# A change to a kernel

A Trainium2 kernel in raw Bass. Each change is traced through the code before it is run; then its result is given, and at the end why.

## The inputs

From the reference program:

~~~python
D_MODEL = 1024
BATCH = 1
SEQ = 1024
DEPTH = 2
DEC_BATCH = 8
DEC_SEQ = 8
PAST_LEN = 4096
PAGE_SIZE = 128
N_MIXERS = 2
N_ATT_LAYERS = (DEPTH + 1) // 2
N_SG_LAYERS = DEPTH // 2
HEAD_DIM = 128
N_HEADS = D_MODEL // HEAD_DIM
N_KV_HEADS = 2
GROUP = N_HEADS // N_KV_HEADS
IDX_HEADS = 4
IDX_DIM = 64
IDX_SCALE = (IDX_DIM ** -0.5) * (IDX_HEADS ** -0.5)
TOPK_MAX = 256
Q_BLOCK = 64
CHUNK = 128
SG_WIDTH = D_MODEL
SG_GROUPS = 8
SG_GROUP_DIM = SG_WIDTH // SG_GROUPS
D_FF = -(-8 * D_MODEL // (3 * 256)) * 256
ATT_SIZES = (N_HEADS * HEAD_DIM, N_KV_HEADS * HEAD_DIM, N_KV_HEADS * HEAD_DIM,
             IDX_HEADS * IDX_DIM, IDX_DIM, IDX_HEADS)
ATT_IN = sum(ATT_SIZES)
ATT_SPLITS = tuple(int(c) for c in np.cumsum(ATT_SIZES)[:-1])
EPS = 1e-6
kernel_name = "dsa_gmlp_hybrid_decode_step"
_drawn_inputs = setup_inputs
def setup_inputs(seed: int = 0) -> dict:
    key = jax.random.key(seed)
    ks = jax.random.split(key, 24)
    n_pages = PAST_LEN // PAGE_SIZE
    n_used = DEC_BATCH * n_pages
    n_pool = n_used + n_used // 4
    f32 = jnp.float32
    def nrm(k, shape, scale=1.0):
        return jax.random.normal(k, shape, f32) * scale
    perm = jax.random.permutation(ks[0], n_pool)
    page_table = perm[:n_used].reshape(DEC_BATCH, n_pages).astype(jnp.int32)
    return {
        "x_prompt": nrm(ks[1], (BATCH, SEQ, D_MODEL)),
        "x_sample": nrm(ks[2], (DEC_BATCH, DEC_SEQ, D_MODEL)),
        "cache_k": nrm(ks[3], (N_ATT_LAYERS, n_pool, PAGE_SIZE, N_KV_HEADS, HEAD_DIM)),
        "cache_v": nrm(ks[4], (N_ATT_LAYERS, n_pool, PAGE_SIZE, N_KV_HEADS, HEAD_DIM)),
        "cache_kidx": nrm(ks[5], (N_ATT_LAYERS, n_pool, PAGE_SIZE, IDX_DIM)),
        "page_table": page_table,
        "norm_mix": 1.0 + nrm(ks[6], (DEPTH, D_MODEL), 0.02),
        "norm_ffn": 1.0 + nrm(ks[7], (DEPTH, D_MODEL), 0.02),
        "att_w_in": nrm(ks[8], (N_ATT_LAYERS, D_MODEL, ATT_IN), D_MODEL ** -0.5),
        "att_q_norm": 1.0 + nrm(ks[9], (N_ATT_LAYERS, HEAD_DIM), 0.02),
        "att_k_norm": 1.0 + nrm(ks[10], (N_ATT_LAYERS, HEAD_DIM), 0.02),
        "att_w_out": nrm(ks[11], (N_ATT_LAYERS, N_HEADS * HEAD_DIM, D_MODEL), (N_HEADS * HEAD_DIM) ** -0.5),
        "sg_w_in": nrm(ks[12], (N_SG_LAYERS, D_MODEL, 2 * SG_WIDTH), D_MODEL ** -0.5),
        "sg_v_norm": 1.0 + nrm(ks[13], (N_SG_LAYERS, SG_WIDTH), 0.02),
        "sg_w_s": nrm(ks[14], (N_SG_LAYERS, SG_GROUPS, CHUNK, CHUNK), CHUNK ** -0.5),
        "sg_b_s": 1.0 + nrm(ks[15], (N_SG_LAYERS, SG_GROUPS, CHUNK), 0.1),
        "sg_w_out": nrm(ks[16], (N_SG_LAYERS, SG_WIDTH, D_MODEL), SG_WIDTH ** -0.5),
        "ffn_w_gu": nrm(ks[17], (DEPTH, D_MODEL, 2 * D_FF), D_MODEL ** -0.5),
        "ffn_w_down": nrm(ks[18], (DEPTH, D_FF, D_MODEL), D_FF ** -0.5),
    }
def setup_inputs(seed=0):
    import zlib
    import numpy as np
    out = dict(_drawn_inputs(seed))
    spreads = {}
    factors = {'norm_ffn': 2.799, 'att_q_norm': 8.0, 'sg_v_norm': 7.514, 'sg_b_s': 3.913}
    for name, (base, spread) in spreads.items():
        noise = np.random.default_rng([zlib.crc32(name.encode()), seed]).standard_normal(out[name].shape)
        drawn = base * np.exp(spread * noise) if base else spread * noise
        out[name] = __import__('jax').numpy.asarray(drawn.astype(out[name].dtype))
    for name, factor in factors.items():
        out[name] = (out[name] * factor).astype(out[name].dtype)
    return out
~~~

## The kernel

This version passes the check below. Parts that the changes do not touch are left out, as marked.

~~~python
from contextlib import ExitStack
import numpy as np
import concourse.bass as bass
from concourse import mybir
F32 = mybir.dt.float32
F32R = mybir.dt.float32r
BF16 = mybir.dt.bfloat16
I32 = mybir.dt.int32
ALU = mybir.AluOpType
ACT = mybir.ActivationFunctionType
AX = mybir.AxisListType
P = 128
D = 1024
KT = D // P
# ... lines 15 to 17 left out
TOK = SEQ + NS
# ... lines 19 to 33 left out
NC3 = len(CHUNKS)
NTT = SEQ // P + 1
QT, KTILE, VTILE, QITILE, KITILE = 0, 8, 10, 12, 14
NPROJ = 12
KIW = ID + IH
IDX_TILES = 3
SP_TILES = tuple(range(TOPK // P, SEQ // P))
SP_OFF = {i: sum((j + 1) * P for j in SP_TILES if j < i) for i in SP_TILES}
# ... lines 42 to 47 left out
LATE = 2
# ... lines 49 to 52 left out
class Scope:
# ... lines 54 to 62 left out
    def sb(self, name, shape, dtype=F32, side="left"):
        return self.ctx.enter_context(self.nc.sbuf_tensor(f"{self.name}_{name}", shape, dtype, side=side))
    def over(self, name, shape, dtype, offset):
        return self.nc.alloc_sbuf_tensor_at(f"{self.name}_{name}", shape, dtype, offset=offset)
    def ps(self, name, shape, dtype=F32):
        return self.ctx.enter_context(self.nc.psum_tensor(f"{self.name}_{name}", shape, dtype))
    def sem(self, name):
        s = self.ctx.enter_context(self.nc.semaphore(f"{self.name}_{name}"))
        self.sems.append(s)
        return s
# ... lines 73 to 81 left out
    def at(self, S, name, shape, dtype, slot, more=0):
        return S.over(name, shape, dtype, self.base + slot * self.SLOT + more)
# ... lines 84 to 90 left out
class Rstd:
    def __init__(self, S, sums, columns, width, name="", like=None, out=None):
        self.sums, self.width = sums, width
        if like is None:
            self.mean, self.root, self.y, self.a, self.r = (S.sb(name + n, [P, columns]) for n in
                                                            ("mean", "root", "rinv", "newton", "rstd"))
        else:
            self.mean, self.root, self.y, self.a = (v[:, out[1]] for v in (like.mean, like.root, like.y, like.a))
            self.r = out[0][:, out[1]]
        self.root_ready, self.link = S.sem(name + "root_ready"), S.sem(name + "rstd_link")
        self.READY = 6
    def scalar(self, nc, act):
        act.wait_ge(self.link, 1)
        nc.scalar.activation(self.root[:, :], self.mean[:, :], ACT.Sqrt).then_inc(self.root_ready, 1)
    def vector(self, nc, dve):
        self.begin(nc, dve)
        self.rest(nc, dve)
    def begin(self, nc, dve):
        nc.vector.tensor_scalar(self.mean[:, :], self.sums, 1.0 / self.width, EPS, ALU.mult, ALU.add).then_inc(self.link, 1)
    def rest(self, nc, dve):
        dve.wait_ge(self.root_ready, 1)
        nc.vector.reciprocal(self.y[:, :], self.root[:, :]).then_inc(self.link, 1)
        dve.wait_ge(self.link, 2)
        nc.vector.tensor_tensor(self.a[:, :], self.y[:, :], self.y[:, :], ALU.mult).then_inc(self.link, 1)
        dve.wait_ge(self.link, 3)
        nc.vector.tensor_tensor(self.a[:, :], self.a[:, :], self.mean[:, :], ALU.mult).then_inc(self.link, 1)
        dve.wait_ge(self.link, 4)
        nc.vector.tensor_scalar(self.a[:, :], self.a[:, :], -0.5, 1.5, ALU.mult, ALU.add).then_inc(self.link, 1)
        dve.wait_ge(self.link, 5)
        nc.vector.tensor_tensor(self.r[:, :], self.a[:, :], self.y[:, :], ALU.mult).then_inc(self.link, 1)
def column_sums(nc, out, squares, ones):
    for t in range(NTT):
# ... lines 123 to 128 stand in the diff
        last = nc.tensor.matmul(out[:, t * P:(t + 1) * P - skip], columns[:, t:t + 1].to_broadcast([P, P]),
                                ident[:, skip:P], start=True, stop=True)
    return last
def squares(norm, nc, act):
    for k in range(KT):
        if k >= 2:
            act.wait_ge(norm.sq_added, max(1, k - 2))
        nc.scalar.activation(norm.sq[k % 2], norm.x(k), ACT.Square).then_inc(norm.sq_ready, 1)
def add_squares(norm, nc, dve):
    dve.wait_ge(norm.sq_ready, 2)
    nc.vector.tensor_tensor(norm.acc, norm.sq[0], norm.sq[1], ALU.add).then_inc(norm.sq_added, 1)
    for k in range(2, KT):
        dve.wait_ge(norm.sq_ready, k + 1)
        dve.wait_ge(norm.sq_added, k - 1)
        nc.vector.tensor_tensor(norm.acc, norm.acc, norm.sq[k % 2], ALU.add).then_inc(norm.sq_added, 1)
class LateNorm:
    PIECES = ((0, 4, 0), (4, 8, 1), (8, NTT, 0))
    def __init__(self, S, x, gain, width, g, tmp, hi, lo, rows=None):
        self.x, self.gain, self.g, self.hi, self.lo = x, gain, g, hi, lo
        self.sq, self.acc = [tmp[:, 0, :], tmp[:, 1, :]], tmp[:, 2, :]
        self.rows = S.sb("rstd_rows", [P, TOK]) if rows is None else rows
        self.spread, self.sums = S.ps("spread", [P, 512]), S.ps("sums", [P, 512])
# ... lines 151 to 165 left out
        for i, (t0, t1, bank) in enumerate(self.PIECES):
# ... lines 167 to 174 left out
        for i, (t0, t1, bank) in enumerate(self.PIECES):
# ... lines 176 to 192 left out
    def __init__(self, T, W, name, tile, primed=True, ahead=2, columns=P):
        self.W, self.tile, self.primed, self.ahead, self.columns = W, tile, primed, ahead, columns
# ... lines 195 to 206 left out
def first_tile(nc, pe, W, banks, x_parts, x_ready, products, columns=P, made=0):
    for k in range(KT):
        if k >= made:
            pe.wait_ge(x_ready, k + 1 - made)
# ... lines 211 to 219 left out
HALF = KH * P
B11, T1, T2, B21, T3, B22, T4 = range(7)
# ... lines 222 to 224 left out
FRESH = (True, True, True, False, True, True, False)
# ... lines 226 to 231 stand in the diff
    def hi(self, i, k):
# ... lines 233 to 235 left out
DOWN = (B11, B21, T2, T3, T1, T4, B22)
# ... lines 237 to 246 left out
def ffn_operands(S, arena, ahead, later=True):
    tiles = {piece: ahead[:, n, :] for n, piece in enumerate(AHEAD)}
    if later:
        rest = arena.at(S, "x_later", [P, 14, TOK], F32R, 0)
        late = [(i, k) for i in (T3, B22, T4) for k in range(KH)] + [(T2, KH - 1), (B21, KH - 1)]
        tiles.update({piece: rest[:, n, :] for n, piece in enumerate(late)})
    return Operands(tiles)
# ... lines 254 to 259 left out
    for at, pieces in GATE_SLOTS.items():
# ... lines 261 to 268 left out
class Ahead:
    def __init__(self, S, xT, order, ahead, ops, gain, sq_acc, sq, saved):
        self.xT, self.order, self.ops, self.gain, self.sq_acc, self.sq, self.saved = xT, order, ops, gain, sq_acc, sq, saved
        self.steps, self.splits, self.takes, made = [], [], [], []
        for o in order:
            before, own = [p for p in made if p in ahead], (B11, o) if o < KH else (B21, o - KH)
            made = [(T1, o)] if o < KH else [(i, o - KH) for i in (T2, T3, T4)]
# ... lines 276 to 280 left out
        self.squared, self.added, self.scaled, self.hi_ready, self.lo_ready, self.made = (
            S.sem(n) for n in ("squared", "sq_added", "scaled", "op_hi", "op_lo", "op_sum"))
# ... lines 283 to 298 left out
    def scalar(self, nc, act, j, ready, count):
        before, own, _ = self.steps[j]
# ... lines 301 to 314 left out
    def take(self, nc, dve, i, k):
        first, second, far = (block_of(self.xT, n, k) for n in (T1, T3, B22))
        if i == T1:
            dve.wait_ge(self.lo_ready, self.split_count(B11, k))
            nc.vector.tensor_tensor(first, second, first, ALU.subtract).then_inc(self.made, 1)
        elif i == T2:
            dve.wait_ge(self.scaled, self.scaled_count(k + KH))
            dve.wait_ge(self.lo_ready, self.split_count(T1, k))
            nc.vector.tensor_tensor(first, far, first, ALU.subtract).then_inc(self.made, 1)
        elif i == T3:
            dve.wait_ge(self.made, self.take_count(T1, k))
            nc.vector.tensor_tensor(second, far, second, ALU.subtract).then_inc(self.made, 1)
        else:
            dve.wait_ge(self.made, self.take_count(T2, k))
            dve.wait_ge(self.lo_ready, self.split_count(B21, k))
            own = block_of(self.xT, T4, k)
            nc.vector.tensor_tensor(own, own, first, ALU.subtract).then_inc(self.made, 1)
    def vector(self, nc, dve, j):
        before, own, made = self.steps[j]
        for piece in before:
            self.low(nc, dve, *piece)
        if j:
            dve.wait_ge(self.squared, j + 1)
            if j >= 2:
                dve.wait_ge(self.added, j - 1)
            nc.vector.tensor_tensor(self.sq_acc, self.sq_acc, self.sq, ALU.add).then_inc(self.added, 1)
        self.low(nc, dve, *own)
        for piece in made:
            self.take(nc, dve, *piece)
# ... lines 344 to 360 stand in the diff
        def _(sp):
            def load(n):
                if n - 2 > 0:
                    sp.wait_ge(w_lo_ready, n - 2)
                weight_tile(sp, n, W.as_tile(n % 2), w_loaded[n % 2])
# ... lines 366 to 369 left out
            if back is not None:
                for n in range(KT):
                    sp.dma_start(xT[:, n, :], back[:, n, :]).then_inc(x_back[n], 16)
            for n in range(KT):
                sp.wait_ge(evacuated, NC3 * (n + 1))
                sp.dma_start(x_saved[:, n, :], xT[:, n, :]).then_inc(saved[n], 16)
# ... lines 376 to 401 left out
        def _(dve):
# ... lines 403 to 406 left out
            def drain(n):
                if back is not None:
                    dve.wait_ge(x_back[n], 16)
# ... lines 410 to 413 left out
            if source is not None:
                for k in range(made, KT):
                    dve.wait_ge(src_hi, k + 1 - made)
# ... lines 417 to 420 left out
            for n in range(2, KT):
                split(n)
                early.vector(nc, dve, n - 2)
                drain(n - 1)
            nxt.low(nc, dve)
# ... lines 426 to 433 stand in the diff
                if n == 0 and source is not None:
                    first_tile(nc, pe, W, banks, x_parts, src_lo, products, made=made)
# ... lines 436 to 438 left out
                for c, (a, w) in enumerate(CHUNKS):
                    if n >= 2:
                        pe.wait_ge(evacuated, NC3 * (n - 2) + c + 1)
                    for k in range(KT):
                        for j, (part, m) in enumerate(W.parts(n % 2)):
                            last = nc.tensor.matmul(banks[NC3 * (n % 2) + c][:, 0:w], part[:, k * P:(k + 1) * P],
# ... lines 445 to 453 stand in the diff
    LAST = FT - 1
# ... lines 455 to 457 left out
    OUTS = len(FOLDED_OUTS)
    SETS = len(sets)
    tiles = tuple(k + h for k in range(KH) for h in (0, KH))
    with Scope(nc, name) as S:
        ops = ffn_operands(S, arena, ahead)
        wh, wl = (arena.at(S, n, [P, 3, HALF], F32R, 14, 12 * HALF * i) for i, n in enumerate(("w_hi_more", "w_lo_more")))
        E, rows, both, g0 = (arena.at(S, n, [P, w], F32, 14, 24 * HALF + more) for n, w, more in (
            ("w_sum", HALF, 0), ("rows", TOK, 4 * HALF), ("t_u2", TOK, 4 * HALF + 4 * TOK), ("gate0", H2, 4 * HALF + 8 * TOK)))
        u4 = arena.at(S, "u4", [P, H2], F32, 34)
        more_sums = arena.at(S, "more_sums", [P, H2 + 2 * P], F32, 34)
# ... lines 468 to 474 stand in the diff
        stage_hi = [xT[:, t, 0:H2].bitcast(F32R) for t in STAGE_TILES + (0,)]
        stage_lo = [xT[:, t, H2:TOK].bitcast(F32R) for t in STAGE_TILES] + [xT[:, 1, 0:H2].bitcast(F32R)]
        acc = S.ps("acc", [P, 8 * 512])
# ... lines 478 to 484 stand in the diff
        xw_hi, xw_lo, t_made = S.sem("xw_hi"), S.sem("xw_lo"), S.sem("t_made")
        last_squared, last_scaled, summed, spread, rows_ready = (
            S.sem(n) for n in ("last_squared", "last_scaled", "summed", "spread", "rows_ready"))
# ... lines 488 to 502 left out
        d_copied, d_added, x_back, back_added = (S.sem(n) for n in ("d_copied", "d_added", "x_back", "back_added"))
# ... lines 504 to 537 left out
        def read_of(z, n):
            if z < OUTS:
                return (d_copied, len(COPIES) * z + COPIES.index(n) + 1) if n in COPIES else (d_added, len(ADDS) * z + ADDS.index(n) + 1)
            return d_added, len(ADDS) * OUTS + PRODUCTS * (z - OUTS) + n + 1
# ... lines 542 to 546 left out
        bank_of = lambda z, n: ((3 if z % 2 else 0), 1, 2)[{0: 0, 2: 0, 4: 0, 6: 0, 1: 1, 3: 2, 5: 2}[n]]
# ... lines 548 to 554 stand in the diff
            sq_acc, sq = arena.at(S, "sq_acc", [P, TOK], F32, 18), arena.at(S, "sq", [P, TOK], F32, 19)
            early = Ahead(S, xT, [o for o in tiles if o != KT - 1], GATE_AHEAD, gate_operands(S, arena, next_low), next_gain,
                          sq_acc[:, :], sq[:, :], saved)
        block = S.block()
        @block.sync
        def _(sp):
            def load_set(n):
# ... lines 562 to 565 left out
            def store_act(n):
                sp.wait_ge(act_ready, 2 * n + 2)
                sp.dma_start(a_kept[n, :, 0:H2], a0).then_inc(act_stored, 16)
                sp.dma_start(a_kept[n, :, H2:TOK], a1).then_inc(act_stored, 16)
            def store_last():
                sp.wait_ge(act_ready, 2 * LAST + 2)
                sp.dma_start(a_kept[LAST, :, 0:H2], b21).then_inc(act_stored, 16)
                sp.dma_start(a_kept[LAST, :, H2:TOK], b22).then_inc(act_stored, 16)
            def keep(m, i):
                sp.wait_ge(kept_lo, kept_count(m, i))
                if i == T1:
                    sp.dma_start(o_kept[m, i, :, 0:H2], xT[:, 0, 0:H2]).then_inc(stage_stored[3], 16)
# ... lines 578 to 723 left out
        def _(act):
# ... lines 725 to 730 left out
            def w_high(n, i, source, ready, need, free):
# ... lines 732 to 734 left out
                nc.scalar.activation(w_parts(i)[0], source, ACT.Copy).then_inc(w_hi_ready, 1)
# ... lines 736 to 747 left out
            def high_22(n, free):
                if isinstance(n, int) and n == 0:
                    w_high(n, 6, A22, own.loaded[1], 16, free)
                else:
# ... lines 752 to 758 stand in the diff
                act.wait_ge(ready, n + 1)
# ... lines 760 to 769 left out
            nc.scalar.activation(rows[:, :], xT[:, KT - 1, :], ACT.Square).then_inc(last_squared, 1)
            act.wait_ge(last_squared, 1)
            act.wait_ge(last_saved, 16)
            nc.scalar.activation(xT[:, KT - 1, :], xT[:, KT - 1, :], ACT.Copy, scale=gain[:, KT - 1:KT]).then_inc(last_scaled, 1)
# ... lines 774 to 929 left out
        def _(dve):
# ... lines 931 to 934 left out
            def take(i):
                k = KH - 1
                first, second = block_of(xT, T1, k), block_of(xT, T3, k)
                if i == T2:
                    dve.wait_ge(last_scaled, 1)
                    nc.vector.tensor_tensor(first, block_of(xT, B22, k), first, ALU.subtract).then_inc(t_made, 1)
                elif i == T3:
                    dve.wait_ge(last_scaled, 1)
                    nc.vector.tensor_tensor(second, block_of(xT, B22, k), second, ALU.subtract).then_inc(t_made, 1)
                else:
                    dve.wait_ge(t_made, sum_later(T2, k))
                    dve.wait_ge(xw_lo, split_count(B21, k))
                    own_block = block_of(xT, T4, k)
                    nc.vector.tensor_tensor(own_block, own_block, first, ALU.subtract).then_inc(t_made, 1)
# ... lines 949 to 1070 left out
            sum_1(0)
# ... lines 1072 to 1087 stand in the diff
            R.rest(nc, dve)
            for k in range(KH - 1):
                low(T3, k)
# ... lines 1091 to 1225 left out
            for z in range(SETS):
                more, adds, backs = z + 1 < SETS, z >= OUTS, OUTS <= z < 2 * OUTS
# ... lines 1228 to 1271 left out
            def drain(q):
                o = tiles[q]
                z = SETS - OUTS + FOLDED_OUTS.index(o % KH)
                for n in (6, 1, 5, 4):
                    dve.wait_ge(*read_of(z, n))
# ... lines 1277 to 1286 left out
            if nxt is not None:
                nxt.low(nc, dve)
            if coming is not None:
# ... lines 1290 to 1298 stand in the diff
            FREE_NOW = {3: t_ready, 5: u2_ready, 6: c22_ready}
            def product(n, p, first):
                if not (first and NEEDS[p] == A_1):
# ... lines 1302 to 1307 left out
                for k in range(KH):
                    if first and (p, k) in SPLIT_LATER:
                        pe.wait_ge(xw_lo, split_count(p, k))
                    for c in range(2):
                        for j, (w, x) in enumerate(((w_hi, ops.hi), (w_hi, ops.lo), (w_lo, ops.hi))):
                            last = nc.tensor.matmul(bank(2 * PAIR[p] + c)[:, 0:QC], w[:, k * P:(k + 1) * P],
                                                    x(p, k)[:, c * QC:(c + 1) * QC],
                                                    start=FRESH[p] and k == 0 and j == 0, stop=k == KH - 1 and j == 2,
# ... lines 1316 to 1324 stand in the diff
                if i == 2:
# ... lines 1326 to 1371 left out
            for q in range(len(tiles)):
                pe.wait_ge(d_lo_ready, flat_count(q))
                if q < 2:
                    for n in ((6, 1), (5,))[q]:
                        pe.wait_ge(*read_of(SETS - 2 if n == 6 else SETS - 1, n))
                steps = [(c, k) for c in range(NC3) for k in range(NFLAT)] if q else [(c, k) for k in range(NFLAT) for c in range(NC3)]
                for c, k in steps:
# ... lines 1379 to 1383 left out
                    hi, lo = (ops.tiles[n] for n in FLAT_TILES[k])
                    for j, (part, x) in enumerate(((W.hi, hi), (W.hi, lo), (W.lo, hi))):
                        last = nc.tensor.matmul(bank(NC3 * (q % 2) + c)[:, 0:w], part[:, q % 2, k * P:(k + 1) * P],
                                                x[:, a:a + w],
# ... lines 1388 to 1397 stand in the diff
        tr = [S.ps(f"tr{i}", [P, 512]) for i in range(4)]
        gain_nat, gain_tr = S.sb("gain_nat", [GAINS * KT, P]), S.ps("gain_tr", [P, 512])
# ... lines 1400 to 1405 left out
        rows = lambda n: P if n < TILES else NS
# ... lines 1407 to 1461 left out
def store_stage(nc, xT, y_prompt, y_sample, arena, g):
# ... lines 1463 to 1465 left out
    DEEP, HALF = 4, D // 2
    with Scope(nc, "store") as S:
# ... lines 1468 to 1472 left out
        rows = lambda n: P if n < TILES - 1 else NS
# ... lines 1474 to 1499 left out
        def _(sp):
            for n in range(TILES):
                for h in range(2):
                    sp.wait_ge(copied[h], n + 1)
                    sp.dma_start(dst(n, h), y_nat[0:rows(n), n % DEEP, h * HALF:(h + 1) * HALF]).then_inc(stored[n % DEEP][h], 16)
# ... lines 1505 to 1507 left out
class MixWeights:
    ROW = (0, 64, 96)
    HIGH = P
    def __init__(self, S, arena, ws_nat):
# ... lines 1512 to 1515 left out
        self.ones = arena.at(S, "bias_ones", [self.HIGH, P], BF16, 16, 6 * KT * P + 4 * KT * NS)
        self.ws_loaded, self.bias_loaded, self.small_loaded = S.sem("ws_loaded"), S.sem("bias_loaded"), S.sem("small_loaded")
# ... lines 1518 to 1524 stand in the diff
    wi = w_in.rearrange("(k p) (n c) -> n p k c", p=P, c=P)
    column = lambda n: n if n < KH else n + KH
    SPLIT_LATER = later_than(GATE_AHEAD)
    with Scope(nc, "sgin") as S:
        ops = gate_operands(S, arena, x_low)
        rows, both = arena.at(S, "rows", [P, TOK], F32, 12), arena.at(S, "t_u2", [P, TOK], F32, 13)
        wh, wl = (arena.at(S, n, [P, 3, HALF], F32R, 30, 12 * HALF * i) for i, n in enumerate(("w_hi_more", "w_lo_more")))
        E, v_acc, v_sq = (arena.at(S, n, [P, w], F32, 30, 24 * HALF + more) for n, w, more in (
# ... lines 1533 to 1544 stand in the diff
        slot = lambda part, more, i: part[:, i // 2, HALF * (i % 2):HALF * (i % 2 + 1)] if i < 4 else more[:, i - 4, :]
        w_parts = lambda i: (slot(W.hi, wh, i), slot(W.lo, wl, i))
        xw_hi, xw_lo, t_made = S.sem("xw_hi"), S.sem("xw_lo"), S.sem("t_made")
        last_squared, last_scaled, summed, spread, rows_ready = (
            S.sem(n) for n in ("last_squared", "last_scaled", "summed", "spread", "rows_ready"))
# ... lines 1550 to 1792 left out
        def _(dve):
# ... lines 1794 to 1797 left out
            def take(i):
                k = KH - 1
                first, second = block_of(xT, T1, k), block_of(xT, T3, k)
                if i == T2:
                    dve.wait_ge(last_scaled, 1)
                    nc.vector.tensor_tensor(first, block_of(xT, B22, k), first, ALU.subtract).then_inc(t_made, 1)
                elif i == T3:
                    dve.wait_ge(last_scaled, 1)
                    nc.vector.tensor_tensor(second, block_of(xT, B22, k), second, ALU.subtract).then_inc(t_made, 1)
                else:
                    dve.wait_ge(t_made, sum_later(T2, k))
                    dve.wait_ge(xw_lo, split_count(B21, k))
                    own_block = block_of(xT, T4, k)
                    nc.vector.tensor_tensor(own_block, own_block, first, ALU.subtract).then_inc(t_made, 1)
# ... lines 1812 to 1889 left out
            sum_1(0)
# ... lines 1891 to 1906 stand in the diff
            R.rest(nc, dve)
            low(T3, KH - 2)
            w_low(0, 5, A_S4, A12)
            low(T3, KH - 1)
# ... lines 1911 to 2025 left out
        def _(pe):
            def product(n, p):
# ... lines 2028 to 2036 left out
                for k in range(KH):
                    if n == 0 and (p, k) in SPLIT_LATER:
                        pe.wait_ge(xw_lo, split_count(p, k))
                    for c in range(2):
                        for j, (w, x) in enumerate(((w_hi, ops.hi), (w_hi, ops.lo), (w_lo, ops.hi))):
                            last = nc.tensor.matmul(bank(2 * PAIR[p] + c)[:, 0:QC], w[:, k * P:(k + 1) * P],
                                                    x(p, k)[:, c * QC:(c + 1) * QC],
                                                    start=FRESH[p] and k == 0 and j == 0, stop=k == KH - 1 and j == 2,
# ... lines 2045 to 2053 stand in the diff
                if i == 2:
# ... lines 2055 to 2119 left out
                nc.tensor.matmul(bank(4)[:, t:t + 1], v_acc[:, a:a + P], g["ones"][:, 0:1], start=True, stop=True)
            nc.tensor.matmul(bank(4)[0:NS, NTT - 1:NTT], v_acc[:, SEQ:TOK], g["ones"][:, 0:1], start=True,
                             stop=True).then_inc(v_right_sums, 1)
# ... lines 2123 to 2140 left out
                        last = nc.tensor.matmul(bank(1)[:, t:t + 1], v_acc[:, t * P:(t + 1) * P], g["ones"][:, 0:1], start=True,
                                                stop=True)
# ... lines 2143 to 2147 left out
    def __init__(self, S, name, sets, level, by_act, by_dve, first=0, junk=None):
        self.sets, self.level, self.by_act, self.by_dve, self.first = sets, level, by_act, by_dve, first
# ... lines 2150 to 2156 left out
        self.begun, self.added, self.counted, self.compared, self.dropped, self.leveled, self.settled = (
            S.sem(f"{name}_{n}") for n in ("limits", "added", "counted", "compared", "dropped", "leveled", "settled"))
# ... lines 2159 to 2208 left out
        level, at = self.level[:, :], 5 + len(self.sets)
# ... lines 2210 to 2219 left out
        self.above, self.at, self.keep_ready, self.ranked, self.kept, self.selected, self.written = (
            S.sem(f"{name}_{n}") for n in ("above", "at", "keep_ready", "ranked", "kept", "selected", "written"))
# ... lines 2222 to 2251 left out
        self.all, self.at = proj[:, :, :].rearrange("p t n -> p (t n)"), 3 * TOK
    def take(self, n):
        self.at += n
        assert self.at <= NPROJ * TOK
        return self.all[:, self.at - n:self.at]
# ... lines 2257 to 2277 left out
        self.W = W
        self.full = w_in[:, 0:KITILE * P].rearrange("(k p) (n c) -> n p k c", p=P, c=P)
        self.last = w_in.rearrange("(k p) n -> p k n", p=P)[:, :, KITILE * P:KITILE * P + KIW]
# ... lines 2281 to 2299 left out
        self.rows = cache_kidx.rearrange("n (r k) d -> (n r) (k d)", k=UK)
# ... lines 2301 to 2315 left out
        acc = S.ps("acc", [P, 2 * NC3 * 512])
# ... lines 2317 to 2440 left out
    rows = lambda n: P if n < NTT - 1 else NS
# ... lines 2442 to 2478 left out
        bank = lambda i: banks[:, 512 * i:512 * (i + 1)]
        logits, tr, part = [bank(0), bank(1)], [bank(2), bank(3)], [bank(4), bank(5)]
        wb, small = S.ps("wb", [P, 512]), S.ps("small", [P, 512])
        products, relu_ready, summed, masked = (S.sem(n) for n in ("products", "relu_ready", "summed", "masked"))
# ... lines 2483 to 2561 left out
            nc.tensor.matmul(wb[:, 0:NS * IH], g["ones"][0:IH, :], w_row[:, :, :, :].rearrange("p b q h -> p (b q h)"),
                             start=True, stop=True).then_inc(wb_ready, 1)
# ... lines 2564 to 2675 left out
        self.sums, n = sums, 2 * NTT
# ... lines 2677 to 2686 left out
        at = self.LINKS * p
# ... lines 2688 to 2697 left out
def search_stage(nc, proj, q_gain, k_gain, W, weights, x_parts, rows, v_nat, k_outs, Ss, ms, spread, r_kept, ring,
                 Sp, last_level, g):
    k_p, k_s = k_outs
    HEADS = NH + NKV
# ... lines 2702 to 2722 left out
        gain = S.sb("gain", [P, 2])
# ... lines 2724 to 2729 left out
        count, total, at_s, first, keep = (S.sb(n, [P, w]) for n, w in (("count", 3), ("total", 1), ("at_s", 1), ("first", 1),
                                                                         ("keep", 2)))
        k_nat = proj[:, VTILE, 0:2 * NKV * HD].rearrange("p (s x) -> p s x", s=2)
        sq = proj[:, VTILE + 1, :]
        acc = S.ps("acc", [P, 2 * NC3 * 512])
        banks = [acc[:, 512 * i:512 * (i + 1)] for i in range(2 * NC3)]
        small, tr = S.ps("small", [P, 512]), S.ps("tr", [P, 512])
        sums, r_tr = small[:, 0:HEADS * NTT], tr[0:2 * NTT, 0:P]
        R = PairRstd(S, sums)
# ... lines 2739 to 2744 left out
        added, swapped, totalled, dropped, leveled, settled, exact = (
            S.sem(n) for n in ("added", "swapped", "totalled", "dropped", "leveled", "settled", "exact"))
        above, at, above_counted, crossed, tail, selected, sp_zero = (
            S.sem(n) for n in ("above", "at", "above_counted", "crossed", "tail", "selected", "sp_zero"))
# ... lines 2749 to 3079 left out
SPLIT_HEADS = 5
# ... lines 3081 to 3305 left out
UW = UK * NKV * HD
OWN = 6
# ... lines 3308 to 3317 left out
        spare = proj[:, VTILE:, :].rearrange("p t n -> p (t n)")
        own = self.own = S.sb("ring", [P, OWN, UW], side="right")
        self.slot = [own[:, OWN - 1 - j, :] for j in range(OWN)] + [spare[:, j * UW:(j + 1) * UW] for j in range(RING - OWN)]
# ... lines 3321 to 3323 left out
        self.rows = {"k": cache_k.rearrange("n (r k) h d -> (n r) (k h d)", k=UK),
                     "v": cache_v.rearrange("n (r k) h d -> (n r) (k h d)", k=UK)}
    def gather(self, pool, u):
        kind, pr, c, half = self.uses[u]
# ... lines 3328 to 3332 left out
def sample_attention_stage(nc, proj, v_nat, ms, spread, ring, Sp, level, mp, g):
# ... lines 3334 to 3355 left out
        pr, j = group_of(S + 1)
        return [(pr, j)] + ([(pr, PG - 1)] if j == STEPS - 1 else [])
    turns = [("k", 0, q) for q in range(4)]
    for S in range(LAST):
# ... lines 3360 to 3362 left out
    with Scope(nc, "satt") as S:
        qs = S.sb("qs", [P, NB, NKV, GR, NQ])
        KT_ = S.sb("KT", [P, 2, 4, 512])
        prob = S.sb("prob", [P, 2, PAST + NS])
        probT = S.sb("probT", [P, PR, 512])
        early = Search(S, "early", [(Sp[:, SP_OFF[i]:SP_OFF[i] + (i + 1) * P], (i + 1) * P) for i in SP_TILES[:-LATE]], level,
                       (3, 2), (1, 0))
        spare = KT_[:, :, :, :].rearrange("p s q n -> p (s q n)")
        at = lambda i: spare[:, 768 * i:768 * (i + 1)]
# ... lines 3372 to 3578 left out
            def bank(pr, i):
                use = SB * pr + i
                dve.wait_ge(scored, use + 1)
                if pr >= 2:
                    dve.wait_ge(p_turned, PG * (pr - 2) + i + 1)
                w = 512 if i < STEPS else NS
                nc.vector.tensor_scalar(prob[:, pr % 2, i * 512:i * 512 + w], sc[use % 2][:, 0:w], 0.0, None, ALU.add, ALU.max,
                                        accum_out=tops[:, pr % 2, i:i + 1]).then_inc(sc_copied, 1)
# ... lines 3587 to 3649 left out
def trunk(nc, a, o):
    with Scope(nc, "trunk") as T, nc.allow_non_contiguous_dma(reason="a few small vectors and 8 x 8 blocks"):
        g = {"ones": T.sb("ones", [P, P]), "ident": T.sb("ident", [P, P])}
        g["gains"] = T.sb("gains", [P, GAINS * KT])
        gain = lambda i: g["gains"][:, i * KT:(i + 1) * KT]
        rows_of = lambda v: v.rearrange("a (k p) -> (a k) p", p=P)
        unit_row, pt = T.sb("unit_row", [P, NB, UNITS], I32), T.sb("pt", [P, NB, UNITS], I32)
        pt_loaded = T.sem("pt_loaded")
        x_kept = nc.dram_tensor("x_kept", (P, KT, TOK), F32, kind="Internal").ap()
        x_saved = [nc.dram_tensor(f"x_saved{i}", (P, KT, TOK), F32, kind="Internal").ap() for i in range(3)]
# ... lines 3660 to 3666 stand in the diff
            pairs = S.sb("x_pairs", [P, KT, 2, TOK], F32R, side="right")
# ... lines 3668 to 3676 left out
        attout, sgin, sgout = (tiles_of(w) for w in (a["att_w_out"][0], a["sg_w_in"][0], a["sg_w_out"][0]))
        gate_tiles = sgin
        sgin = lambda eng, n, dst, sem: gate_tiles(eng, KH * n, dst, sem)
# ... lines 3680 to 3684 left out
        with Scope(nc, "att") as A:
            arena = Arena(aligned(nc.sbuf_base))
            proj = A.sb("proj", [P, NPROJ, TOK])
            X, I, cache = Scope(nc, "attx"), Scope(nc, "idx"), Scope(nc, "cache")
            X.__enter__()
            H = Scope(nc, "attxm")
            H.__enter__()
            x_parts, W, rows = parts(H), Weights(H, "w"), H.sb("rows", [P, TOK], side="right")
            weights = InWeights(X, W, a["att_w_in"][0])
            first = Next(X, W, "index", weights.tile, columns=KIW)
# ... lines 3695 to 3706 left out
            with Scope(nc, "masks") as C:
# ... lines 3708 to 3726 left out
                xT, W = T.sb("xT", [P, KT, TOK], side="right"), Weights(T, "w")
                x = lambda k: xT[:, k, :]
                first = {n: Next(T, W, n, t, True, {"sgout": 1}.get(n, 2))
                         for n, t in (("attout", attout), ("ffn0", ffn[0]), ("sgin", sgin), ("sgout", sgout), ("ffn1", ffn[1]))}
                x_parts = arena.at(T, "x_hi", [P, KT, TOK], F32R, 12), arena.at(T, "x_lo", [P, KT, TOK], F32R, 0)
                prompt_attention_stage(nc, proj, v_nat, Sp, level, mp, last_level, xT, x_kept, v_outs, x_parts, first["attout"], g)
# ... lines 3733 to 3755 stand in the diff
       "att_q_norm", "att_k_norm", "att_w_out", "sg_w_in", "sg_v_norm", "sg_w_s", "sg_b_s", "sg_w_out", "ffn_w_gu",
       "ffn_w_down")
OUTS = {
    "y_prompt": (1, SEQ, D), "y_sample": (NB, NQ, D), "k_prompt": (1, 1, SEQ, NKV, HD), "v_prompt": (1, 1, SEQ, NKV, HD),
# ... lines 3760 to 3773 left out
~~~

## The check

Each version is built for the chip and then run in the instruction-level simulator with its race detector on. The run must end, and the outputs must be finite and agree with the reference within bounds. A version can fail by a data race, a semaphore race, a deadlock, NaN or inf, wrong values, a read of memory that it has not written, or a refusal by the build. The simulator fills memory that was never written with NaN and refuses most reads of bytes that still belong to an earlier tile. The race detector takes semaphore waits and drains, with what follows from them, as order. Queue order serves between TensorE's matmuls and transposes, except in the row-tile case below; on another engine it does not order a compute instruction's write after an earlier compute instruction's read, whatever the distance. It also counts as data races, when nothing orders them, two engines on one PSUM bank and 32-partition quadrant, reads included; two matmuls from different row tiles of one tiling mode into one bank and quadrant; and two Pool instructions in which different Q7 cores both read or both write the same 16 partitions, the cores being counted from each operand's start partition. A wait on an engine's compute instruction covers its earlier compute instructions. Most reads of SBUF or PSUM bytes last written under another tensor's name are refused, padding included.

## Change 1, to the kernel above

~~~diff
--- before.py
+++ after.py
@@ -123,6 +123,11 @@
         a = min(t * P, TOK - P)
         last = nc.tensor.matmul(out[:, t:t + 1], squares[:, a:a + P], ones[:, 0:1], start=True, stop=True)
     return last
+def column_sums_wide(nc, out, squares, ones):
+    for t in range(NTT):
+        a = min(t * P, TOK - P)
+        last = nc.tensor.matmul(out[:, t:t + SUM_W], squares[:, a:a + P], ones[:, 0:SUM_W], start=True, stop=True)
+    return last
 def spread_rows(nc, out, columns, ident):
     for t in range(NTT):
         skip = t * P - min(t * P, TOK - P)
@@ -226,6 +231,7 @@
 OPERANDS = PRODUCTS * KH
 AHEAD = [(i, k) for i in (B11, T1) for k in range(KH)] + [(i, k) for i in (T2, B21) for k in range(KH - 1)]
 SUMS_LATER = [(i, KH - 1) for i in (T2, T3, T4)]
+SUM_W = 96
 class Operands:
     def __init__(self, tiles):
         self.tiles = tiles
@@ -344,17 +350,17 @@
     def vector_rest(self, nc, dve):
         for piece in self.rest:
             self.low(nc, dve, *piece)
-def residual_stage(nc, name, W, own, x_parts, weight_tile, xT, x_saved, last_saved, gain, early_sums, spare, ops, g, nxt, source=None, made=0, back=None):
+def residual_stage(nc, name, W, own, x_parts, weight_tile, xT, x_saved, last_saved, gain, spare, ops, g, nxt, source=None, made=0, back=None):
     with Scope(nc, name) as S:
         hi, lo = x_parts
-        acc, sums = S.ps("acc", [P, 2 * NC3 * 512]), S.ps("sums", [P, 512])
+        acc = S.ps("acc", [P, 2 * NC3 * 512])
         banks = [acc[:, 512 * i:512 * (i + 1)] for i in range(2 * NC3)]
         products, evacuated = S.sem("products"), S.sem("evacuated")
         w_loaded = [S.sem("w_loaded0"), S.sem("w_loaded1")]
         w_hi_ready, w_lo_ready = S.sem("w_hi_ready"), S.sem("w_lo_ready")
         saved = [S.sem(f"saved{n}") for n in range(KT - 1)] + [last_saved]
         src_hi, src_lo = S.sem("src_hi"), S.sem("src_lo")
-        summed, x_back = S.sem("summed"), [S.sem(f"x_back{n}") for n in range(KT)]
+        x_back = [S.sem(f"x_back{n}") for n in range(KT)]
         early = Ahead(S, xT, list(range(KT - 1)), AHEAD, ops, gain, spare[0], spare[1], saved)
         block = S.block()
         @block.sync
@@ -426,8 +432,6 @@
             early.vector(nc, dve, KT - 2)
             early.vector_rest(nc, dve)
             drain(KT - 1)
-            dve.wait_ge(summed, 1)
-            nc.vector.tensor_copy(early_sums[:, :], sums[:, 0:NTT])
         @block.tensor
         def _(pe):
             for n in range(KT):
@@ -445,9 +449,7 @@
                                                     x_parts[m][:, k, a:a + w],
                                                     start=(k == 0 and j == 0), stop=(k == KT - 1 and j == 2))
                     last.then_inc(products, 1)
-            pe.wait_ge(early.added, KT - 2)
-            column_sums(nc, sums, spare[0], g["ones"]).then_inc(summed, 1)
-def ffn_stage(nc, name, W, own, xT, x_saved, last_saved, a_kept, o_kept, gain, early_sums, arena, ahead, w_gu, w_down, g, nxt=None, coming=None):
+def ffn_stage(nc, name, W, own, xT, x_saved, last_saved, a_kept, o_kept, gain, sq_before, arena, ahead, w_gu, w_down, g, nxt=None, coming=None):
     gu = w_gu.rearrange("(k p) (n c) -> n p k c", p=P, c=P)
     dn = w_down.rearrange("(k p) (n c) -> n p k c", p=P, c=P)
     dn_pairs = w_down.rearrange("(m h p) (n c) -> n h p m c", h=2, p=P, c=P)
@@ -468,7 +470,7 @@
         back = arena.at(S, "x_back", [P, 2, TOK], F32, 14, 28 * HALF)
         other_raw = arena.at(S, "other_raw", [P, 2, 3 * P], F32, 14, 28 * HALF + 8 * TOK)
         t, u2 = both[:, 0:H2], both[:, H2:TOK]
-        sums_in, mean_in = S.sb("sums_in", [P, NTT]), S.sem("mean_in")
+        sq_total = S.sem("sq_total")
         c22, g1, c21, a0, a1 = (xT[:, i, H2:TOK] for i in (0, 1, 2, 4, 5))
         b21, b22 = (xT[:, i, 0:H2] for i in (4, 5))
         raw_block = {B11: a0, T1: a0, T2: a0, T3: a1, B21: b21, T4: b21, B22: b22}
@@ -478,7 +480,7 @@
         bank = lambda i: acc[:, 512 * i:512 * (i + 1)]
         pair = lambda i: acc[:, 1024 * i:1024 * (i + 1)].rearrange("p (c n) -> p c n", c=2)[:, :, 0:QC]
         two = lambda v: v.rearrange("p (c n) -> p c n", c=2)
-        R = Rstd(S, sums_in[:, :], NTT, D)
+        R = Rstd(S, bank(6)[:, 0:NTT], NTT, D)
         A11, A12, A21, A22 = W.raw[:, 0, 0:HALF], W.raw[:, 0, HALF:D], W.raw[:, 1, 0:HALF], W.raw[:, 1, HALF:D]
         slot = lambda part, more, i: part[:, i // 2, HALF * (i % 2):HALF * (i % 2 + 1)] if i < 4 else more[:, i - 4, :]
         w_parts = lambda i: (slot(W.hi, wh, i), slot(W.lo, wl, i))
@@ -548,7 +550,6 @@
         SPLIT_LATER = later_than(AHEAD)
         split_count = lambda i, k: SPLIT_LATER.index((i, k)) + 1
         sum_later = lambda i, k: SUMS_LATER.index((i, k)) + 1
-        early_summed = S.sem("early_summed")
         if coming is not None:
             next_low, next_gain, next_saved, next_last = coming
             saved = [S.sem(f"saved{o}") for o in range(KT - 1)] + [next_last]
@@ -752,7 +753,9 @@
                     w_high(n, 6, A22, w_loaded[1], 16 * n, free)
             def copy_t(n):
                 act.wait_ge(products, PRODUCTS * n + 1)
-                if not (isinstance(n, int) and n == 0):
+                if isinstance(n, int) and n == 0:
+                    act.wait_ge(sq_total, 1)
+                else:
                     act.wait_ge(u2_ready, n)
                 nc.scalar.activation(two(t), pair(0), ACT.Copy).then_inc(t_ready, 1)
             def silu(n, gate, ready, done):
@@ -1072,16 +1075,16 @@
             w_low(0, 2, A_S1, E[:, :])
             sum_3(0)
             sum_2(0)
+            dve.wait_ge(last_squared, 1)
+            nc.vector.tensor_tensor(rows[:, :], rows[:, :], sq_before, ALU.add).then_inc(sq_total, 1)
             take(T2)
             w_low(0, 3, A_S2, E[:, :])
             low(T2, KH - 1)
             low(B21, KH - 1)
             w_low(0, 6, A_22, A22)
+            take(T3)
             dve.wait_ge(summed, 1)
-            nc.vector.tensor_tensor(sums_in[:, :], bank(6)[:, 0:NTT], early_sums[:, :], ALU.add).then_inc(mean_in, 1)
-            dve.wait_ge(mean_in, 1)
             R.begin(nc, dve)
-            take(T3)
             take(T4)
             w_low(0, 4, A_S3, A21)
             sum_4(0)
@@ -1290,9 +1293,6 @@
                 early.vector(nc, dve, KT - 2)
                 early.vector_rest(nc, dve)
             drain(len(tiles) - 1)
-            if coming is not None:
-                dve.wait_ge(early_summed, 1)
-                nc.vector.tensor_copy(early_sums[:, :], bank(6)[:, 0:NTT])
         @block.tensor
         def _(pe):
             FREE = {0: g0_ready, 1: u4_ready, 2: c12_ready, 4: c21_ready}
@@ -1316,9 +1316,9 @@
                                                     skip_group_check=True)
                 last.then_inc(products, 1)
             product(0, 0, True)
-            pe.wait_ge(last_squared, 1)
-            column_sums(nc, bank(6), rows, g["ones"]).then_inc(summed, 1)
             product(0, 1, True)
+            pe.wait_ge(sq_total, 1)
+            column_sums_wide(nc, bank(6), rows, g["ones"]).then_inc(summed, 1)
             product(0, 2, True)
             pe.wait_ge(R.link, R.READY)
             for i, (t0, t1, b) in enumerate(((0, 4, 7), (4, 8, 6), (8, NTT, 7))):
@@ -1388,10 +1388,6 @@
                                                 start=(k == 0 and j == 0), stop=(k == NFLAT - 1 and j == 2))
                     if k == NFLAT - 1:
                         last.then_inc(d_products, 1)
-            if coming is not None:
-                pe.wait_ge(early.added, KT - 2)
-                pe.wait_ge(*read_of(SETS - 1, 6))
-                column_sums(nc, bank(6), sq_acc, g["ones"]).then_inc(early_summed, 1)
 def load_stage(nc, x_prompt, x_sample, gains, x_nat, xT, g, nxt):
     TILES = SEQ // P
     with Scope(nc, "load") as S:
@@ -1518,7 +1514,7 @@
 V_PLACE = (4, 6, 0, 2, 5, 7, 1, 3)
 TURN_ORDER = (5, 6, 7, 0, 1, 2, 3, 4, 8)
 RIGHT_TILES = 3
-def gate_stage(nc, W, own, nxt, xT, last_saved, gain, v_gain, early_sums, arena, x_low, u_kept, v_rstd, M, x_parts, sgv_out, w_in, w_s,
+def gate_stage(nc, W, own, nxt, xT, last_saved, gain, v_gain, sq_before, arena, x_low, u_kept, v_rstd, M, x_parts, sgv_out, w_in, w_s,
                b_s, g):
     SETS = KT
     LAST = SETS - 1
@@ -1533,12 +1529,12 @@
             ("w_sum", HALF, 0), ("v_acc", TOK, 4 * HALF), ("v_sq", H2, 4 * HALF + 4 * TOK)))
         t, u2 = both[:, 0:H2], both[:, H2:TOK]
         u4 = t
-        sums_in, mean_in = S.sb("sums_in", [P, NTT]), S.sem("mean_in")
+        sq_total = S.sem("sq_total")
         acc = S.ps("acc", [P, 8 * 512])
         bank = lambda i: acc[:, 512 * i:512 * (i + 1)]
         pair = lambda i: acc[:, 1024 * i:1024 * (i + 1)].rearrange("p (c n) -> p c n", c=2)[:, :, 0:QC]
         two = lambda v: v.rearrange("p (c n) -> p c n", c=2)
-        R = Rstd(S, sums_in[:, :], NTT, D)
+        R = Rstd(S, bank(6)[:, 0:NTT], NTT, D)
         V_right = Rstd(S, bank(4)[:, 5:NTT], NTT, D, "v_right_", like=R, out=(v_rstd, slice(5, NTT)))
         V_left = Rstd(S, bank(1)[:, 0:5], NTT, D, "v_left_", like=R, out=(v_rstd, slice(0, 5)))
         A11, A12, A21, A22 = W.raw[:, 0, 0:HALF], W.raw[:, 0, HALF:D], W.raw[:, 1, 0:HALF], W.raw[:, 1, HALF:D]
@@ -1891,16 +1887,16 @@
             w_low(0, 2, A_S1, E[:, :])
             sum_3(0)
             sum_2(0)
+            dve.wait_ge(last_squared, 1)
+            nc.vector.tensor_tensor(rows[:, :], rows[:, :], sq_before, ALU.add).then_inc(sq_total, 1)
             take(T2)
             w_low(0, 3, A_S2, E[:, :])
             low(T2, KH - 1)
             low(B21, KH - 1)
             w_low(0, 6, A_22, A22)
+            take(T3)
             dve.wait_ge(summed, 1)
-            nc.vector.tensor_tensor(sums_in[:, :], bank(6)[:, 0:NTT], early_sums[:, :], ALU.add).then_inc(mean_in, 1)
-            dve.wait_ge(mean_in, 1)
             R.begin(nc, dve)
-            take(T3)
             take(T4)
             w_low(0, 4, A_S3, A21)
             sum_4(0)
@@ -2045,9 +2041,9 @@
                                                     skip_group_check=True)
                 last.then_inc(products, 1)
             product(0, 0)
-            pe.wait_ge(last_squared, 1)
-            column_sums(nc, bank(6), rows, g["ones"]).then_inc(summed, 1)
             product(0, 1)
+            pe.wait_ge(sq_total, 1)
+            column_sums_wide(nc, bank(6), rows, g["ones"]).then_inc(summed, 1)
             product(0, 2)
             pe.wait_ge(R.link, R.READY)
             for i, (t0, t1, b) in enumerate(((0, 4, 7), (4, 8, 6), (8, NTT, 7))):
@@ -3660,7 +3656,6 @@
         u_kept = nc.dram_tensor("u_kept", (KT, P, TOK), F32, kind="Internal").ap()
         a_kept = [nc.dram_tensor(f"a_kept{i}", (FT, P, TOK), F32, kind="Internal").ap() for i in range(2)]
         o_kept = [nc.dram_tensor(f"o_kept{i}", (FOLDED, PRODUCTS, P, TOK), F32, kind="Internal").ap() for i in range(2)]
-        early_sums = T.sb("early_sums", [P, NTT])
         last_saved = [T.sem(f"last_saved{i}") for i in range(3)]
         r_kept = nc.dram_tensor("r_kept", ((NH + NKV) // 2, 2 * NTT, P), F32, kind="Internal").ap()
         def parts(S):
@@ -3733,23 +3728,25 @@
             ahead = [arena.at(T, f"x_ahead{i}", [P, len(AHEAD), TOK], F32R, 20) for i in range(2)]
             x_low = arena.at(T, "x_low", [P, 20, TOK], F32R, 0)
             with Scope(nc, "attoutx") as X:
-                residual_stage(nc, "attout", W, first["attout"], x_parts, attout, xT, x_saved[0], last_saved[0], gain(2), early_sums,
+                residual_stage(nc, "attout", W, first["attout"], x_parts, attout, xT, x_saved[0], last_saved[0], gain(2),
                                (proj[:, KT, :], proj[:, KT + 1, :]), ffn_operands(X, arena, ahead[0], False), g, first["ffn0"], source=proj, made=SPLIT_HEADS)
         with Scope(nc, "rest") as F:
             F.sb("arena", [P, Arena.SIZE // 4])
-            ffn_stage(nc, "ffn0", W, first["ffn0"], xT, x_saved[0], last_saved[0], a_kept[0], o_kept[0], gain(2), early_sums, arena, ahead[0],
+            sums_at = [arena.at(F, f"sq_before{n}", [P, TOK], F32, slot, more)[:, :] for n, (slot, more) in
+                       enumerate(((KT, 0), (18, 0), (14, 28 * HALF + 4 * TOK)))]
+            ffn_stage(nc, "ffn0", W, first["ffn0"], xT, x_saved[0], last_saved[0], a_kept[0], o_kept[0], gain(2), sums_at[0], arena, ahead[0],
                       a["ffn_w_gu"][0], a["ffn_w_down"][0], g, first["sgin"],
                       coming=(x_low, gain(1), x_saved[2], last_saved[2]))
             with Scope(nc, "sg") as G:
                 v_rstd = G.sb("v_rstd", [P, NTT])[:, :]
                 M = MixWeights(G, arena, W.raw[:, 1, :])
                 pr = tuple(arena.at(G, n, [P, KT, TOK], F32R, KT * i) for i, n in enumerate(("x_hi", "x_lo")))
-                gate_stage(nc, W, first["sgin"], first["sgout"], xT, last_saved[2], gain(1), gain(4), early_sums, arena, x_low, u_kept,
+                gate_stage(nc, W, first["sgin"], first["sgout"], xT, last_saved[2], gain(1), gain(4), sums_at[1], arena, x_low, u_kept,
                            v_rstd, M, pr, o["sgv_sample"].rearrange("a b q d -> (a b q) d"), a["sg_w_in"][0], a["sg_w_s"][0], a["sg_b_s"][0], g)
-                spare = arena.at(G, "spare", [P, 2, TOK], F32, 16)
-                residual_stage(nc, "sgout", W, first["sgout"], pr, sgout, xT, x_saved[1], last_saved[1], gain(3), early_sums,
-                               (spare[:, 0, :], spare[:, 1, :]), ffn_operands(G, arena, ahead[1], False), g, first["ffn1"], back=x_saved[2])
-            ffn_stage(nc, "ffn1", W, first["ffn1"], xT, x_saved[1], last_saved[1], a_kept[1], o_kept[1], gain(3), early_sums, arena, ahead[1],
+                square = arena.at(G, "square", [P, TOK], F32, 16)
+                residual_stage(nc, "sgout", W, first["sgout"], pr, sgout, xT, x_saved[1], last_saved[1], gain(3),
+                               (sums_at[2], square[:, :]), ffn_operands(G, arena, ahead[1], False), g, first["ffn1"], back=x_saved[2])
+            ffn_stage(nc, "ffn1", W, first["ffn1"], xT, x_saved[1], last_saved[1], a_kept[1], o_kept[1], gain(3), sums_at[2], arena, ahead[1],
                       a["ffn_w_gu"][1], a["ffn_w_down"][1], g)
             store_stage(nc, xT, o["y_prompt"], o["y_sample"], arena, g)
 INS = ("x_prompt", "x_sample", "cache_k", "cache_v", "cache_kidx", "page_table", "norm_mix", "norm_ffn", "att_w_in",
~~~

### Trace

1. Hunks in order.
- `column_sums_wide` is new: nine matmuls into `out[:, t:t + SUM_W]`, with `SUM_W = 96`.
- `residual_stage` loses the `sums` bank, `summed`, the final copy into `early_sums` and the final column sums.
- `ffn_stage` takes `sq_before`. `sums_in` and `mean_in` go, `sq_total` comes, and `R` reads `bank(6)[:, 0:NTT]`.
- `early_summed` goes, and `copy_t` waits on `sq_total` for set 0.
- The DVE part adds `sq_before` into `rows`, and `take(T3)` moves before `R.begin`.
- The `coming` tail loses its copy and its sums.
- On TensorE the sums move behind `product(0, 1)`.
- `gate_stage` gets the same edits, without a `copy_t`, `early_summed` or `coming` tail hunk.
- The trunk drops `early_sums`, creates `sums_at` in scope `rest` at slot KT, at slot 18 and at slot 14 + 28\*HALF + 4\*TOK, and passes `sums_at[2]` to `sgout`.

2. Wide sums. TOK = 1024 + 64 = 1088 and NTT = 9. Trip t=0 writes columns 0..95 with sums of tokens 0..127. Trip t=4 writes 4..99, leaving column 3 from t=3. Trip t=8 has a = 960 and writes 8..103. Do later trips damage column t? Trip t+1 starts at t+1, so column t keeps its own value. All 96 columns of `ones` give the same sum. `start=True` clears bits, not data, so earlier columns survive. The Trainium skill's PSUM page keeps one output within 512 fp32 columns; 104 fits. Matmuls complete in program order, so the single increment on the last one covers nine.

3. Bank 6 between stages of use. Can `product(0, 2)` overwrite the sums? In the old order both products 1 and 2 ran while DVE could still be reading bank 6, with no wait between, so a passing version needs those pairs elsewhere; the PAIR constants themselves are left out. The spread into bank 6 follows `pe.wait_ge(R.link, R.READY)`, value 6, and `begin` is link increment 1. The read of bank 6 therefore ends before that write.

4. Add into `rows`. `dve.wait_ge(last_squared, 1)` orders ACT's square before the in-place add, and `sq_total` orders the add before the matmul reads. Input and output have the same shape [P, 1088], fp32, in SBUF, starting at partition 0, which is legal on VectorE. DVE instructions here carry their order through `sq_total` and `summed`.

5. `copy_t` and the aliasing in `ffn1`. `both` lies at 24\*HALF + 4\*HALF + 4\*TOK from slot 14, and `sums_at[2]` at 28\*HALF + 4\*TOK from slot 14: the same bytes. `copy_t` writes `t = both[:, 0:H2]`. Could it destroy the accumulated squares first? `act.wait_ge(sq_total, 1)` closes that for the half t. Whether ACT is needed by DVE's earlier `w_low` calls behind `copy_t(0)` depends on left-out lines of ACT's program, so a cycle is not shown.

6. Bytes of `sums_at[2]` in `sgout`. The passing `proj` has rows of TOK fp32, 4352 bytes, matching slots as used by `x_ahead` at 20. HALF = 4\*128 = 512, so the offset is 14336 + 4352 = 18688 bytes, 4.29 slots. The tensor spans slots 18.29 to 19.29. `pr` takes 0..15, `square` 16, `ahead[1]` 20..33 (14 pieces). No overlap. `sgout` writes it through `spare[0]` and `ffn1` reads the same handle, so the name matches.

7. Names for `ffn0`. Who writes slot 8 before `ffn_stage` "ffn0" reads it? `attout` is given `(proj[:, KT, :], proj[:, KT + 1, :])`; `Ahead` accumulates into `proj[:, 8, :]`, tensor `att_proj`. `ffn0` reads `sums_at[0]`, made by `arena.at(F, f"sq_before{n}", ...)` through `alloc_sbuf_tensor_at`, a separate tensor of scope `rest`. The base is `Arena(aligned(nc.sbuf_base))`, taken just before `proj` is allocated, so the bytes coincide. Does anything write them under the new name first? The only user of `sums_at[0]` is `ffn_stage`, whose only printed use is the source of `nc.vector.tensor_tensor(rows[:, :], rows[:, :], sq_before, ALU.add)`. No write under that name exists. The bytes were last written as `att_proj`, and most reads of bytes last written under another tensor's name are refused.

8. Contrast with the other handovers: `ahead[0]` and `x_parts` are created once and the same handle goes to the writer and the reader. `early_sums` was one tensor `T.sb("early_sums", ...)` throughout. The change gives up that identity for index 0.

9. Names for the gate stage. `ffn0` with `coming` writes its squares into `arena.at(S, "sq_acc", [P, TOK], F32, 18)`, where S is the stage scope. `gate_stage` reads `sums_at[1]`, named `sq_before1`, at slot 18. Again nothing writes under the read name, so a second refusal of the same sort waits behind the first. Whether gate operands touch slot 18 of `x_low` before the read rests on left-out lines.

10. Removed waits. `pe.wait_ge(early.added, KT - 2)` protected only the removed sums; block ends separate stages. In `ffn0`, slot 8 is also piece (T4, 0) of `x_later`; the shown `low` calls before the add concern other pieces, and T4 comes after `R.rest` in what is printed. Moving `take(T3)` ahead leaves its `last_scaled` wait in place, and both TensorE's sums and `take(T3)` are independent of each other.

11. Weighing. Arithmetic, bank use and the printed waits hold. The two name changes are independent of schedule: `ffn0`'s add into `rows` reads slot 8 under `sq_before0` although `att_proj` wrote it. That is met first; the `gate_stage` read at slot 18 would follow. The expected end is a refused read of data held under another tensor.

Verdict before the run: it reads memory that it has not written, or goes out of bounds (chance of passing: 11 in 100).

### Result

The version read memory that it had not written, or went out of bounds.

~~~text
RuntimeError: Attempt to read data for sbuf tensor rest_sq_before0_11125 (id: 119) accessed memory that's potentially conflicting with
  - att_proj (line 64, 
~~~

## Trying a fix

Step 7 found it: `rest_sq_before0_11125` is `sums_at[0]`, read by the add in "ffn0", and `att_proj` is the tensor that `spare[0]` wrote; the message is cut after "line 64,". Step 9's slot 18 has the same slip. Each writer needs its reader's handle.

~~~diff
--- before.py
+++ after.py
@@ -552,7 +552,7 @@
         sum_later = lambda i, k: SUMS_LATER.index((i, k)) + 1
         if coming is not None:
-            next_low, next_gain, next_saved, next_last = coming
+            next_low, next_gain, next_saved, next_last, next_sums = coming
             saved = [S.sem(f"saved{o}") for o in range(KT - 1)] + [next_last]
-            sq_acc, sq = arena.at(S, "sq_acc", [P, TOK], F32, 18), arena.at(S, "sq", [P, TOK], F32, 19)
+            sq_acc, sq = next_sums, arena.at(S, "sq", [P, TOK], F32, 19)
             early = Ahead(S, xT, [o for o in tiles if o != KT - 1], GATE_AHEAD, gate_operands(S, arena, next_low), next_gain,
                           sq_acc[:, :], sq[:, :], saved)
@@ -3728,14 +3728,14 @@
             ahead = [arena.at(T, f"x_ahead{i}", [P, len(AHEAD), TOK], F32R, 20) for i in range(2)]
             x_low = arena.at(T, "x_low", [P, 20, TOK], F32R, 0)
+            sums_at = [arena.at(T, f"sq_before{n}", [P, TOK], F32, slot, more)[:, :] for n, (slot, more) in
+                       enumerate(((KT, 0), (18, 0), (14, 28 * HALF + 4 * TOK)))]
             with Scope(nc, "attoutx") as X:
                 residual_stage(nc, "attout", W, first["attout"], x_parts, attout, xT, x_saved[0], last_saved[0], gain(2),
-                               (proj[:, KT, :], proj[:, KT + 1, :]), ffn_operands(X, arena, ahead[0], False), g, first["ffn0"], source=proj, made=SPLIT_HEADS)
+                               (sums_at[0], proj[:, KT + 1, :]), ffn_operands(X, arena, ahead[0], False), g, first["ffn0"], source=proj, made=SPLIT_HEADS)
         with Scope(nc, "rest") as F:
             F.sb("arena", [P, Arena.SIZE // 4])
-            sums_at = [arena.at(F, f"sq_before{n}", [P, TOK], F32, slot, more)[:, :] for n, (slot, more) in
-                       enumerate(((KT, 0), (18, 0), (14, 28 * HALF + 4 * TOK)))]
             ffn_stage(nc, "ffn0", W, first["ffn0"], xT, x_saved[0], last_saved[0], a_kept[0], o_kept[0], gain(2), sums_at[0], arena, ahead[0],
                       a["ffn_w_gu"][0], a["ffn_w_down"][0], g, first["sgin"],
-                      coming=(x_low, gain(1), x_saved[2], last_saved[2]))
+                      coming=(x_low, gain(1), x_saved[2], last_saved[2], sums_at[1]))
             with Scope(nc, "sg") as G:
                 v_rstd = G.sb("v_rstd", [P, NTT])[:, :]
~~~

Both handovers now keep one tensor from writer to reader, as `sums_at[2]` already does, at unchanged offsets and with no new space. `x_low` and `ahead` show that handles made there outlive scope `att`. The remaining risk is a second fault hidden by the first: a left-out write to slot 18 of `x_low` ahead of the gate stage's add, or a wait cycle behind `copy_t(0)`. Passing is more likely than not. Chance of passing: 72 in 100.

The patched version passed the check.

The pass confirms the shared handles, but not each hunk alone: no run tested the `sums_at[1]` handover by itself. The patched version was not run on a chip. The patch mainly quiets the check: the offsets, instructions and waits that it prints are the same, and only the tensor names agree. It gives up no overlap and no part of the change.

## Why change 1 failed

The deciding rule comes from the check: most reads of bytes last written under another tensor's name are refused, and this add's read is one of them. Before change 1 the sums crossed stages in the single tensor `early_sums`, so writer and reader shared one name.

On a chip the data would likely be right. `Arena(aligned(nc.sbuf_base))` is taken just before `proj` is allocated, and both views are meant as slot 8, so the value read is the one written. `SLOT` and `aligned` are left out, and a chip was not run. The repair mainly satisfies the checker's naming rule, and also removes the reliance on two address formulas agreeing.

The trace in hindsight. The verdict was right, and by the real cause; step 7 decided it. Step 10 misreads the print in two places, neither of which affects the verdict. In `ffn_stage` no `low` call is printed before the add; the printed ones, `low(T2, KH - 1)`, `low(B21, KH - 1)` and `low(T3, k)`, come after it. The printed `take(T4)` stands before `R.rest`, not after it, and no `low` of a T4 piece is printed there. What the print does support is that no printed instruction writes slot 8 of `x_later` before the add.

Recounted: 28\*512 + 4352 = 18688 bytes, 4.29 slots of 4352; 14 pieces fill slots 20 to 33; trip 8 writes columns 8 to 103.

Step 9's second fault, `sq_acc` against `sq_before1`, was not reached in the failing run. The patched version does not have it, because `coming` now carries `sums_at[1]`.

The pass settles, for the simulator only, the doubts of steps 3, 5, 9 and 10, which rested on left-out lines: PAIR, ACT's order, the use of slot 18 and the T4 pieces. Step 6's slot size and step 7's coinciding bytes rest on the unprinted `SLOT` and `aligned`.

To carry over. When a change carries data in overlaid memory, check for each read that its bytes were last written under the same tensor, through whatever view of it, and not only in the same slot.
